# A change to a kernel

A Trainium2 kernel in raw Bass. Each change is traced through the code before it is run; then its result is given, and at the end why.

## The inputs

From the reference program:

~~~python
D_MODEL = 1024
BATCH = 1
SEQ = 256
DEPTH = 2
GRID_W = 64
CTX_LEN = 256
N_MIXERS = 3
MOD_CHUNKS = 6
NORM_EPS = 1e-6
SGU_CHUNK = 128
SGU_WIDTH = 2 * D_MODEL
SGU_GROUPS = 8
SGU_GROUP_DIM = SGU_WIDTH // SGU_GROUPS
POOL_WINDOWS = (2, 4, 8, 16)
POOL_WIDTH = D_MODEL
POOL_GROUPS = len(POOL_WINDOWS)
POOL_GROUP_DIM = POOL_WIDTH // POOL_GROUPS
HEAD_DIM = 128
N_Q_HEADS = D_MODEL // HEAD_DIM
N_KV_HEADS = 2
Q_PER_KV = N_Q_HEADS // N_KV_HEADS
AXIS_DIM = HEAD_DIM // 2
ROPE_THETA = 10000.0
ATTN_BLOCK = 128
PEER_HEADS = 8
PEER_KEYS = 128
PEER_EXPERTS = PEER_KEYS * PEER_KEYS
PEER_TOPK = 16
PEER_QDIM = 256
PEER_HALF = PEER_QDIM // 2
PEER_CHUNK = 128
kernel_name = 'hybrid_diffusion_sgu_pool_gqa_peer'
_drawn_inputs = setup_inputs
def setup_inputs(seed: int = 0) -> dict:
    key = jax.random.key(seed)
    ks = iter(jax.random.split(key, 32))
    def nrm(shape, scale):
        return jax.random.normal(next(ks), shape, jnp.float32) * scale
    d = D_MODEL
    n_sgu = len(range(0, DEPTH, N_MIXERS))
    n_pool = len(range(1, DEPTH, N_MIXERS))
    n_attn = len(range(2, DEPTH, N_MIXERS))
    qkv_w = (N_Q_HEADS + 2 * N_KV_HEADS) * HEAD_DIM
    return {
        'x': nrm((BATCH, SEQ, d), 1.0),
        'c': nrm((BATCH, d), 1.0),
        'ctx': nrm((BATCH, CTX_LEN, d), 1.0),
        'c_ctx': nrm((d,), 1.0),
        'ada_w': nrm((DEPTH, d, MOD_CHUNKS * d), 0.5 * d ** -0.5),
        'ada_b': nrm((DEPTH, MOD_CHUNKS * d), 0.02),
        'norm1_g': 1.0 + nrm((DEPTH, d), 0.05),
        'norm2_g': 1.0 + nrm((DEPTH, d), 0.05),
        'sgu_w_in': nrm((n_sgu, d, 2 * SGU_WIDTH), d ** -0.5),
        'sgu_v_gain': 1.0 + nrm((n_sgu, SGU_WIDTH), 0.05),
        'sgu_w_s': nrm((n_sgu, SGU_GROUPS, SGU_CHUNK, SGU_CHUNK), SGU_CHUNK ** -0.5),
        'sgu_b_s': 1.0 + nrm((n_sgu, SGU_GROUPS, SGU_CHUNK), 0.05),
        'sgu_w_out': nrm((n_sgu, SGU_WIDTH, d), SGU_WIDTH ** -0.5),
        'pool_w_in': nrm((n_pool, d, POOL_WIDTH), d ** -0.5),
        'pool_w_grp': nrm((n_pool, POOL_GROUPS, POOL_GROUP_DIM, POOL_GROUP_DIM), POOL_GROUP_DIM ** -0.5),
        'pool_scale': 1.0 + nrm((n_pool, POOL_WIDTH), 0.05),
        'pool_w_out': nrm((n_pool, POOL_WIDTH, d), POOL_WIDTH ** -0.5),
        'attn_w_qkv': nrm((n_attn, d, qkv_w), d ** -0.5),
        'attn_q_gain': 1.0 + nrm((n_attn, HEAD_DIM), 0.05),
        'attn_k_gain': 1.0 + nrm((n_attn, HEAD_DIM), 0.05),
        'attn_w_o': nrm((n_attn, N_Q_HEADS * HEAD_DIM, d), (N_Q_HEADS * HEAD_DIM) ** -0.5),
        'peer_w_q': nrm((DEPTH, d, PEER_HEADS * PEER_QDIM), d ** -0.5),
        'peer_k1': nrm((DEPTH, PEER_HEADS, PEER_KEYS, PEER_HALF), PEER_HALF ** -0.5),
        'peer_k2': nrm((DEPTH, PEER_HEADS, PEER_KEYS, PEER_HALF), PEER_HALF ** -0.5),
        'peer_u': nrm((DEPTH, PEER_EXPERTS, d), d ** -0.5),
        'peer_v': nrm((DEPTH, PEER_EXPERTS, d), PEER_HEADS ** -0.5),
        'final_gain': 1.0 + nrm((d,), 0.05),
    }
def setup_inputs(seed=0):
    import zlib
    import numpy as np
    out = dict(_drawn_inputs(seed))
    spreads = {}
    factors = {'norm2_g': 2.966, 'sgu_v_gain': 4.01, 'sgu_b_s': 4.168, 'pool_scale': 4.04}
    for name, (base, spread) in spreads.items():
        noise = np.random.default_rng([zlib.crc32(name.encode()), seed]).standard_normal(out[name].shape)
        drawn = base * np.exp(spread * noise) if base else spread * noise
        out[name] = __import__('jax').numpy.asarray(drawn.astype(out[name].dtype))
    for name, factor in factors.items():
        out[name] = (out[name] * factor).astype(out[name].dtype)
    return out
~~~

## The kernel

This version passes the check below. Parts that the changes do not touch are left out, as marked.

~~~python
from contextlib import ExitStack
import concourse.bass as bass
import numpy as np
from concourse import mybir
P = 128
D = 1024
KT = D // P
T = 256
TT = T // P
LAYERS = 2
CHUNKS = 6
EPS = 1e-6
SGU_W = 2048
SGU_FT = SGU_W // P
SGU_G = 8
HEADS = 8
KEYS = 128
TOPK = 16
HK = HEADS * TOPK
PG = 4
PAD = 8
EXP_TILES = KEYS
RAW = 4
BANKS = 4
HALF = 512
ADA_AT = 32
# ... lines 27 to 32 stand in the diff
BASE = {}
TOTAL = 0
for _name, _layer, _tiles in STREAM:
    BASE[_name, _layer] = TOTAL
    TOTAL += _tiles
def build(nc, xt_d, c_d, ada_d, adab_d, n1_d, n2_d, fg_d, w_in_d, vg_d, ws_d, bs_d, w_out_d, p_in_d, p_grp_d,
          ps_d, p_out_d, w_q_d, k1_d, k2_d, u_d, v_d, out_d):
    fp32, f32r, u32 = mybir.dt.float32, mybir.dt.float32r, mybir.dt.uint32
    ALU, ACT, AX = mybir.AluOpType, mybir.ActivationFunctionType, mybir.AxisListType
    ds = bass.ds
    stream_dram = {("w_v", 0): w_in_d[SGU_FT:2 * SGU_FT], ("w_u", 0): w_in_d[0:SGU_FT], ("w_out", 0): w_out_d, ("p_in", 1): p_in_d, ("p_out", 1): p_out_d}
    for layer in range(LAYERS):
        stream_dram["w_q", layer] = w_q_d[layer]
# ... lines 46 to 48 left out
    with ctx:
        def sb(name, shape, dt=fp32, at=None):
            return (at or ctx).enter_context(nc.sbuf_tensor(name, shape, dt))
        def sem(name):
            return ctx.enter_context(nc.semaphore(name))
        XT = sb("XT", [P, KT, T])
        raw = [sb(f"raw{s}", [P, KT * P]) for s in range(RAW)]
        wH = [sb(f"wH{s}", [P, HALF], f32r) for s in range(4)]
        wL = [sb(f"wL{s}", [P, HALF], f32r) for s in range(4)]
        with ExitStack() as one:
            hH = sb("hH", [P, KT, T], f32r, at=one)
            hL = sb("hL", [P, KT, T], f32r, at=one)
            gateH = [sb(f"gateH{x}", [P, T], f32r, at=one) for x in range(2)]
            gateL = [sb(f"gateL{x}", [P, T], f32r, at=one) for x in range(2)]
        with ExitStack() as one:
            oneA_v = [sb(f"oneA_v{x}", [P, GRP, BAND], at=one) for x in range(2)]
            sb("under_oneA_u", [P, 2 * KT * T - 2 * GRP * BAND], at=one)
            oneA_u = [sb(f"oneA_u{x}", [P, GRP, BAND], at=one) for x in range(2)]
        shared = sb("shared", [P, 2 * KT * T + 4 * T])
        oneB = [sb(f"oneB{x}", [P, GRP, KEYS]) for x in range(2)]
        mod = sb("mod", [P, LAYERS * CHUNKS * KT])
        adab = sb("adab", [P, LAYERS * CHUNKS * KT])
        n1 = sb("n1", [P, LAYERS * KT])
        n2 = sb("n2", [P, LAYERS * KT])
# ... lines 73 to 80 left out
        iota = sb("iota", [P, KEYS])
        iota_k = sb("iota_k", [P, TOPK])
# ... lines 83 to 86 left out
        ssum = sb("ssum", [P, TT])
        vstd = sb("vstd", [P, TT])
        ones = sb("ones", [P, 1])
        picks = sb("picks", [P, 3, 2 * GRP])
        sel = sb("sel", [P, 3, TT, HK])
        selT = sb("selT", [P, 3, T])
        with ExitStack() as mix:
            UV = sb("UV", [P, 32, T], at=mix)
            gH = sb("gH", [P, SGU_FT, T], f32r, at=mix)
            gL = sb("gL", [P, SGU_FT, T], f32r, at=mix)
            vtok = sb("vtok", [P, TT, SGU_W], at=mix)
            sq = sb("sq", [P, KT, T], at=mix)
            hf = sb("hf", [P, KT, T], at=mix)
            bs = sb("bs", [P, SGU_G, P], at=mix)
            ws = sb("ws", [P, SGU_G, P], at=mix)
            keys = sb("keys", [P, 2, HEADS, KEYS], at=mix)
            Z = sb("Z", [P, KT, PAD + T + PAD], at=mix)
        with ExitStack() as ad:
            sb("under_ada", [P, ADA_AT * T], at=ad)
            ada = [sb(f"ada{x}", [P, D], at=ad) for x in range(4)]
            acc = sb("acc", [P, 7, D], at=ad)
# ... lines 108 to 119 stand in the diff
            ex = sb("ex", [P, TT, HEADS, TOPK], at=tk)
            zsum = sb("zsum", [P, TT * HEADS], at=tk)
        with ExitStack() as rr:
            R = sb("R", [P, EXP_TILES, T], at=rr)
        with ExitStack() as oo:
            otok = sb("otok", [P, TT, D], at=oo)
        ring = [ctx.enter_context(nc.psum_tensor(f"ring{b}", [P, 512], fp32)) for b in range(BANKS)]
        O = [ctx.enter_context(nc.psum_tensor(f"O{b}", [P, 512], fp32)) for b in range(4)]
        s_first = sem("s_first")
        s_small = sem("s_small")
        s_const = sem("s_const")
        s_silu = sem("s_silu")
# ... lines 132 to 135 left out
        s_raw = [sem(f"s_raw{x}") for x in range(RAW)]
        s_h = sem("s_h")
        s_l0 = sem("s_l0")
        s_l1 = sem("s_l1")
        s_pe = sem("s_pe")
        s_bank_a = sem("s_bank_a")
        s_bank_v = sem("s_bank_v")
        s_res = sem("s_res")
# ... lines 144 to 160 left out
        s_sc = sem("s_sc")
        s_scc = sem("s_scc")
# ... lines 163 to 167 left out
        s_pick = sem("s_pick")
        s_one = sem("s_one")
        s_grid = sem("s_grid")
        s_gated = sem("s_gated")
        s_gH2 = sem("s_gH2")
        s_gL2 = sem("s_gL2")
# ... lines 174 to 177 left out
        s_late = sem("s_late")
        s_vstep = sem("s_vstep")
# ... lines 180 to 183 left out
        def score_bank(b, tt):
            return O[2 * (b % 2) + tt]
        def modcol(layer, chunk, j=0, n=KT):
# ... lines 187 to 197 left out
        ACT_EVACS = 32
        ACT_PER_LAYER = 16 + EXP_TILES
        @block.sync
        def _(sp):
            def load(src, base, i, s, first=False):
                if not first:
                    sp.wait_ge(s_l0, 4 * i + (base + s - 3))
                    sp.wait_ge(s_l1, 4 * i + (base + s - 3))
                tile = src[s] if first else src[ds(4 * i + s, 1)]
                sp.dma_start(raw[s][:, :], tile).then_inc(s_raw[s], 16)
            def load_ada(m, s, first=False):
                if not first:
                    sp.wait_ge(s_acc, m - 3)
                sp.dma_start(ada[s][:, :], ada_d[m] if isinstance(m, int) else ada_d[ds(m, 1)]).then_inc(s_ada[s], 16)
            for dst, src in small_loads[:FIRST]:
                sp.dma_start(dst, src).then_inc(s_first, 16)
            for s in range(4):
                load_ada(s, s, first=True)
            with sp.Fori(1, ADA_FRONT // 4) as i:
                for s in range(4):
                    load_ada(4 * i + s, s)
            for s in range(RAW):
                load(stream_dram["w_v", 0], 0, 0, s, first=True)
# ... lines 221 to 224 left out
            with sp.Fori(1, 16 // 4) as i:
# ... lines 226 to 228 left out
            with sp.Fori(0, (ADA_MLP - 16) // 4) as i:
# ... lines 230 to 232 left out
            with sp.Fori((ADA_MLP - 16) // 4, 16 // 4) as i:
                for s in range(4):
                    load(stream_dram["w_u", 0], W_U, i, s)
            for name, layer, tiles in STREAM[2:]:
                src, base = stream_dram[name, layer], BASE[name, layer]
                beside_ada = (name, layer) == ("v", 0)
                with sp.Fori(0, (ADA_FROM if beside_ada else tiles) // 4) as i:
                    for s in range(4):
                        load(src, base, i, s)
                if beside_ada:
                    with sp.Fori(ADA_FROM // 4, EXP_TILES // 4) as i:
# ... lines 244 to 249 left out
            sp.wait_ge(s_out, 64)
        @block.gpsimd
        def _(pool):
            pool.memset(ident[:, :], 0.0).then_inc(s_const, 1)
            pool.memset(mean_w[:, :], 1.0 / D).then_inc(s_const, 1)
            pool.memset(eps[:, :], EPS).then_inc(s_const, 1)
            pool.memset(ones[:, :], 1.0).then_inc(s_const, 1)
            pool.iota(iota[:, :], [[1, KEYS]], base=0, channel_multiplier=0,
                      allow_small_or_imprecise_dtypes=True).then_inc(s_const, 1)
            pool.iota(iota_k[:, :], [[1, TOPK]], base=0, channel_multiplier=0,
                      allow_small_or_imprecise_dtypes=True).then_inc(s_const, 1)
# ... lines 261 to 280 stand in the diff
                for half in range(2):
                    q = 8 * i + (2 * (base + s) + half)
                    if half == 0:
                        act.wait_ge(s_raw[s % RAW], 16 * i + (base + s) // 4 * 16 + 16)
                    if not (isinstance(q, int) and q < 4):
                        act.wait_ge(s_pe, q - 3)
                    nc.scalar.activation(wH[(2 * s + half) % 4][:, :], raw[s % RAW][:, half * HALF:half * HALF + HALF],
                                         ACT.Copy).then_inc(s_h, 1)
            def ahead(base, i, s):
                split_high(base, i, s + 2)
            def square(j):
                return nc.scalar.activation(sq[:, j, :], XT[:, j, :], ACT.Square).then_inc(s_sq, 1)
            def norm(n):
                act.wait_ge(s_ms, n + 1)
                nc.scalar.activation(std[:, :], O[0][:, 0:T], ACT.Sqrt, bias=eps[:, :]).then_inc(s_std, 1)
# ... lines 296 to 310 left out
            def gated_high(f, count):
                act.wait_ge(s_gf, count)
                nc.scalar.activation(gH[:, f, :], UV[:, SGU_FT + f, :], ACT.Copy).then_inc(s_gH, 1)
# ... lines 314 to 321 left out
            act.wait_ge(s_const, 7)
            norm(0)
            act.wait_ge(s_small, SMALL)
            for layer in range(LAYERS):
                if layer == 0:
                    warm()
                    with act.Fori(0, 16 // 4) as i:
                        for s in range(4):
                            ahead(W_V, i, s)
                            nc.scalar.activation(UV[:, ds(4 * i + (SGU_FT + s), 1), :], ring[s][:, 0:T], ACT.Gelu)\
                                .then_inc(s_bank_a, 1)
                    for t in range(16):
                        ahead(W_U, t // 4, t % 4)
                        nc.scalar.activation(UV[:, t, :], ring[t % 4][:, 0:T], ACT.Gelu).then_inc(s_bank_a, 1)
                        if t < 8:
                            c, f = t // 4, t % 4
                            act.wait_ge(s_vt, t + 1)
                            nc.scalar.activation(vtok[:, c, f * 512:f * 512 + 512], O[f][:, :], ACT.Copy)
# ... lines 340 to 392 left out
                act.wait_ge(s_gated, NGRP * (2 * layer + 1))
                def split_gated(i, s):
                    nc.scalar.activation(gateH[s % 2][:, :], R[:, ds(4 * i + s, 1), :].rearrange("p a t -> p (a t)"),
                                         ACT.Copy).then_inc(s_gH2, 1)
                split_gated(0, 0)
                last = BAND // 4 - 1
# ... lines 399 to 402 left out
                for s in range(4):
                    if s == 3:
                        act.wait_ge(s_gated, NGRP * (2 * layer + 2))
# ... lines 406 to 416 left out
                act.wait_ge(s_pe, 2 * (BASE["v", layer] + EXP_TILES))
                for tt in range(TT):
                    nc.scalar.activation(otok[:, tt, 0:512], O[2 * tt][:, :], ACT.Copy).then_inc(s_oc, 1)
                for j in range(KT):
                    act.wait_ge(s_res, KT * layer + j + 1)
# ... lines 422 to 424 left out
        def _(dve):
# ... lines 426 to 432 left out
            def low_first(base, i, s):
                dve.wait_ge(s_h, 8 * i + (2 * (base + s) + 1))
                nc.vector.tensor_tensor(wL[(2 * s) % 4][:, :], raw[s % RAW][:, 0:HALF],
                                        wH[(2 * s) % 4][:, :].bitcast(fp32), ALU.subtract).then_inc(s_l0, 1)
            def ahead(base, i, s):
                low_first(base, i, s + 2)
            def ada_tile(m, s, turn, chunk, k):
                dve.wait_ge(s_ada[s], 16 * turn)
                a, t, w = acc[:, chunk, :], ada[s][:, :], csT[:, k:k + 1]
                if k == 0:
                    nc.vector.tensor_scalar(a, t, w, None, ALU.mult).then_inc(s_acc, 1)
                else:
                    dve.wait_ge(s_acc, m)
                    nc.vector.scalar_tensor_tensor(a, t, w, a, ALU.mult, ALU.add).then_inc(s_acc, 1)
            def modulations(n, chunks, bank, norms):
                lo, hi = chunks[0] * KT, (chunks[-1] + 1) * KT
                dve.wait_ge(s_modp, n)
                last = step(nc.vector.tensor_tensor(mod[:, lo:hi], bank[:, 0:hi - lo], adab[:, lo:hi], ALU.add))
                after(last)
                for m in norms:
                    gain = (n1, n2)[m % 2]
                    last = step(nc.vector.scalar_tensor_tensor(gs[:, m, :], modcol(m // 2, 3 * (m % 2) + 1), 1.0,
# ... lines 455 to 457 left out
            def norm(n):
                dve.wait_ge(s_std, n + 1)
                after(step(nc.vector.reciprocal(rstd[:, :], std[:, :])))
                def scaled(p):
                    nc.vector.tensor_tensor(sq[:, 2 * p:2 * p + 2, :], XT[:, 2 * p:2 * p + 2, :],
                                            rstd[:, None, :].to_broadcast([P, 2, T]), ALU.mult).then_inc(s_xn, 1)
                def low(p):
                    dve.wait_ge(s_hH, 4 * n + p + 1)
                    nc.vector.tensor_tensor(hL[:, 2 * p:2 * p + 2, :], hf[:, 2 * p:2 * p + 2, :],
                                            hH[:, 2 * p:2 * p + 2, :].bitcast(fp32), ALU.subtract).then_inc(s_hin, 1)
# ... lines 468 to 496 left out
            for layer in range(LAYERS):
                if layer == 0:
# ... lines 499 to 502 left out
                    def gate_tile(f):
                        dve.wait_ge(s_mixed, f + 1)
                        g = f // (SGU_FT // SGU_G)
                        nc.vector.scalar_tensor_tensor(
                            hf[:, f % 8, :].rearrange("p (c t) -> p c t", c=TT),
                            O[f % 4][:, 0:T].rearrange("p (c t) -> p c t", c=TT), vg[:, f:f + 1],
                            bs[:, g:g + 1, :].to_broadcast([P, TT, P]), ALU.mult, ALU.add).then_inc(s_sv, 1)
# ... lines 510 to 514 left out
                    def gated_low(f):
                        dve.wait_ge(s_gH, f + 1)
                        nc.vector.tensor_tensor(gL[:, f, :], UV[:, SGU_FT + f, :], gH[:, f, :].bitcast(fp32),
                                                ALU.subtract).then_inc(s_gL, 1)
# ... lines 519 to 550 left out
                    for j in range(KT):
                        for s in range(2):
                            ahead(W_OUT, j // 2, 2 * (j % 2) + s)
                        dve.wait_ge(s_pe, 2 * (W_OUT + 2 * j + 2))
                        residual(0, 2, j, ring[j % 4]).then_inc(s_bank_v, 1)
                else:
                    base = BASE["p_in", 1]
                    W = PAD + T + PAD
                    lev = [hf[:, :, :].rearrange("p a b -> p (a b)")[:, a * 2 * W:(a + 1) * 2 * W]
                           .rearrange("p (c w) -> p c w", c=2) for a in range(2)]
                    place, hi_t, lo_t = UV[:, 12, :], UV[:, 13, :], UV[:, 14, :]
                    after(step(nc.vector.memset(Z[:, :, 0:PAD], 0.0)))
                    after(step(nc.vector.memset(Z[:, :, PAD + T:], 0.0)))
                    for j in range(KT):
                        ahead(base, j // 4, j % 4)
                        if j == 0:
                            step(nc.vector.tensor_scalar(UV[:, 12, 0:P], iota[:, :], 0.0, None, ALU.add))
                            after(step(nc.vector.tensor_scalar(UV[:, 12, P:T], iota[:, :], float(P), None, ALU.add)))
                        f = POOL_ORDER[j]
                        g = f // 2
                        if j % 2 == 0:
                            half = float(1 << g)
                            step(nc.vector.tensor_scalar(hi_t, place, half, float(T), ALU.add, ALU.min))
                            after(step(nc.vector.tensor_scalar(lo_t, place, -half, 0.0, ALU.add, ALU.max)))
                            after(step(nc.vector.tensor_tensor(hi_t, hi_t, lo_t, ALU.subtract)))
                            after(step(nc.vector.reciprocal(UV[:, 8 + g, :], hi_t)))
                        dve.wait_ge(s_pe, 2 * (base + j + 1))
                        nc.vector.tensor_copy(Z[:, f, PAD:PAD + T], ring[j % 4][:, 0:T]).then_inc(s_bank_v, 1)
# ... lines 579 to 584 left out
                        lo, hi, cur = 1, W - 1, 0
                        for m in range(1, g + 1):
                            r = 1 << (m - 1)
                            lo, hi = lo + r, hi - r
                            after(step(nc.vector.tensor_tensor(lev[1 - cur][:, :, lo:hi], lev[cur][:, :, lo - r:hi - r],
                                                               lev[cur][:, :, lo + r:hi + r], ALU.add)))
                            cur = 1 - cur
                        pooled = vtok[:, 0, 2 * g * T:(2 * g + 2) * T].rearrange("p (c t) -> p c t", c=2)
                        after(step(nc.vector.tensor_tensor(pooled, lev[cur][:, :, PAD:PAD + T],
                                                           UV[:, 8 + g:9 + g, :].to_broadcast([P, 2, T]), ALU.mult)))
                        nc.vector.tensor_tensor(pooled, pooled, z2[:, :, PAD:PAD + T], ALU.subtract).then_inc(s_pooled, 1)
                    def pooled_low(n):
                        f = POOL_ORDER[n]
                        dve.wait_ge(s_gH, SGU_FT + n + 1)
                        nc.vector.tensor_tensor(gL[:, f, :], UV[:, SGU_FT + f, :], gH[:, f, :].bitcast(fp32),
                                                ALU.subtract).then_inc(s_gL, 1)
                    for n, f in enumerate(POOL_ORDER):
                        dve.wait_ge(s_pg, n + 1)
                        nc.vector.tensor_scalar(UV[:, SGU_FT + f, :], pool_bank(n)[:, 0:T], ps[:, f:f + 1], None,
                                                ALU.mult).then_inc(s_gf, 1)
                        if n > 1:
                            pooled_low(n - 2)
                    pooled_low(KT - 2)
                    pooled_low(KT - 1)
                    base = BASE["p_out", 1]
                    for j in range(KT):
                        ahead(base, j // 4, j % 4)
# ... lines 612 to 626 stand in the diff
                    after(a)
# ... lines 628 to 645 stand in the diff
                            after(steps[0])
                            v = top_v[:, tt, :, :].rearrange("p (h s) k -> p h s k", s=2)
                            after(step(nc.vector.tensor_tensor(
                                C[:, :, :].rearrange("p h (a b) -> p h a b", a=TOPK),
                                v[:, :, 0, :, None].to_broadcast([P, HEADS, TOPK, TOPK]),
                                v[:, :, 1, None, :].to_broadcast([P, HEADS, TOPK, TOPK]), ALU.add)))
                        top16(C[:, h, :], best[:, tt, h, :], pos[:, tt, h, :])
                    elif n == 39:
                        after(steps[0])
                        flat = pos[:, :, :, :].rearrange("p t h k -> p t (h k)")
                        step(nc.vector.tensor_scalar(pos_ab[:, 0], flat, 4, None, ALU.logical_shift_right))
                        step(nc.vector.tensor_scalar(pos_ab[:, 1], flat, 15, None, ALU.bitwise_and))
                        b = best[:, :, :, :].rearrange("p t h k -> p (t h) k")
                        nc.vector.tensor_tensor(ex[:, :, :, :].rearrange("p t h k -> p (t h) k"), b,
                                                b[:, :, 0:1].to_broadcast([P, TT * HEADS, TOPK]),
                                                ALU.subtract).then_inc(s_diff, 1)
                        after(steps[0])
                    elif n == 40:
                        step(nc.vector.tensor_copy(ab[:, :, :, :], pos_ab[:, :, :, :]))
                        step(nc.vector.tensor_copy(top_f[:, :, :, :], top_i[:, :, :, :]))
                        after(steps[0])
                    elif n < 57:
                        tt, side, hh, odd = (n - 41) // 8, (n - 41) // 4 % 2, (n - 41) // 2 % 2, (n - 41) % 2
                        half = HK // 2
                        if not odd:
                            after(step(nc.vector.tensor_tensor(
                                M[:, :, :], ab[:, side, tt, hh * half:hh * half + half, None].to_broadcast([P, half, TOPK]),
                                iota_k[:, None, :].to_broadcast([P, half, TOPK]), ALU.is_equal)))
                            keys_of = top_f[:, tt, :, :].rearrange("p (h s) k -> p h s k", s=2)[:, 4 * hh:4 * hh + 4, side, None, :]
                            m4 = M[:, :, :].rearrange("p (h k) a -> p h k a", h=4)
                            after(step(nc.vector.tensor_tensor(m4, m4, keys_of.to_broadcast([P, 4, TOPK, TOPK]), ALU.mult)))
                        else:
                            after(step(nc.vector.tensor_reduce(sel[:, side, tt, hh * half:hh * half + half], M[:, :, :],
                                                               AX.X, ALU.add)))
                    else:
                        dve.wait_ge(s_exp, layer + 1)
                        b = best[:, :, :, :].rearrange("p t h k -> p (t h) k")
                        after(step(nc.vector.tensor_reduce(zsum[:, :], b, AX.X, ALU.add)))
                        after(step(nc.vector.reciprocal(zsum[:, :], zsum[:, :])))
# ... lines 685 to 712 stand in the diff
                    if n < 58:
                        topk_step(n)
                    if n == 62:
                        dve.wait_ge(s_selT, layer + 1)
                        for a in range(3):
# ... lines 718 to 758 stand in the diff
                for j in range(KT):
                    if j % 2 == 0:
                        dve.wait_ge(s_ot, layer * 4 + j // 2 + 1)
                    residual(layer, 5, j, ring[j // 2], j % 2).then_inc(s_res, 1)
                norm(2 * layer + 2)
        @block.tensor
        def _(pe):
            mm = nc.tensor.matmul
            def tile_product(base, i, s, bank, xH, xL, k0=0, first=True, last=True, pairs=None):
                for half in range(2):
                    pe.wait_ge((s_l0, s_l1)[half], 4 * i + (base + s + 1))
                    slot = (2 * s + half) % 4
                    for kk in range(4):
# ... lines 772 to 774 left out
                        a, b = wH[slot][:, kk * P:kk * P + P], wL[slot][:, kk * P:kk * P + P]
                        mm(bank[:, 0:T], a, xH[:, k0 + k, :], start=(first and k == 0), stop=False)
                        mm(bank[:, 0:T], a, xL[:, k0 + k, :], start=False, stop=False)
                        ins = mm(bank[:, 0:T], b, xH[:, k0 + k, :], start=False, stop=(last and k == KT - 1))
                    ins.then_inc(s_pe, 1)
            def stage(name, layer, emptied, before, lo=0, hi=None, norm_n=None):
                base = BASE[name, layer]
                tiles = {n: t for n, l, t in STREAM}[name]
                with pe.Fori(lo // 4, (tiles if hi is None else hi) // 4) as i:
                    for s in range(4):
                        pe.wait_ge(emptied, 4 * i + (before + s + 1))
                        tile_product(base, i, s, ring[s], hH, hL,
                                     pairs=(s_hin, 4 * norm_n) if norm_n is not None and s == 0 else None)
            def mean(n, j):
                pe.wait_ge(s_sq, KT * n + j + 1)
                ins = mm(O[0][:, 0:T], mean_w[:, :], sq[:, j, :], start=(j == 0), stop=(j == KT - 1))
# ... lines 791 to 799 left out
            def mix_tile(f):
                if f == 0:
                    pe.wait_ge(s_vn, TT)
                if f >= 4:
                    pe.wait_ge(s_sv, f - 3)
                for c in range(TT):
                    ins = mm(O[f % 4][:, c * P:c * P + P], vtok[:, c, f * P:f * P + P],
                             ws[:, f // (SGU_FT // SGU_G), :], start=True, stop=True)
                ins.then_inc(s_mixed, 1)
            def group_product(n):
# ... lines 810 to 813 left out
                wg = UV[:, 0:8, :].rearrange("p a b -> p (a b)")
# ... lines 815 to 819 left out
            def scores(layer, j):
                pe.wait_ge(s_bank_a, 4 + ACT_EVACS + ACT_PER_LAYER * layer + j + 1)
                b = j // 4
                if b > 1 and j % 4 == 0:
                    pe.wait_ge(s_scc, 8 * layer + 2 * (b - 1))
                for tt in range(TT):
                    ins = mm(score_bank(b, tt)[:, j % 4 * P:j % 4 * P + P], UV[:, j, tt * P:tt * P + P],
                             keys[:, j % 2, j // 2, :], start=True, stop=True)
                    if j % 4 == 3:
                        ins.then_inc(s_sc, 1)
            pe.wait_ge(s_const, 7)
# ... lines 831 to 835 left out
            for layer in range(LAYERS):
                if layer == 0:
                    stage("w_v", 0, s_bank_a, 0, norm_n=0)
                    for t in range(16):
# ... lines 840 to 851 left out
                        if t == 8:
                            pe.wait_ge(s_vc, 8)
                            modulations(3, ADA_FRONT + ADA_MLP, O[3])
# ... lines 855 to 861 left out
                    for j in range(KT):
# ... lines 863 to 865 left out
                        for kk in range(2):
                            if (j, kk) == (0, 1):
                                pe.wait_ge(s_gL, SGU_FT)
                            tile_product(W_OUT, j // 2, 2 * (j % 2) + kk, ring[j % 4], gH, gL, KT * kk,
                                         first=(kk == 0), last=(kk == 1))
                        if j > 1:
                            mean(1, j - 2)
                else:
                    for j in range(KT):
                        pe.wait_ge(s_bank_v, KT + j + 1)
                        tile_product(BASE["p_in", 1], j // 4, j % 4, ring[j % 4], hH, hL,
                                     pairs=(s_hin, 8) if j == 0 else None)
                        if j == 4:
                            pe.wait_ge(s_late, 48)
# ... lines 880 to 885 left out
                    for j in range(KT):
                        pe.wait_ge(s_bank_v, 2 * KT + j + 1)
                        tile_product(BASE["p_out", 1], j // 4, j % 4, ring[j % 4], gH, gL)
# ... lines 889 to 893 left out
                for t in range(17):
                    if t < 16:
                        pe.wait_ge(s_bank_a, ACT_EVACS + ACT_PER_LAYER * layer + t + 1)
                        tile_product(BASE["w_q", layer], t // 4, t % 4, ring[t % 4], hH, hL,
# ... lines 898 to 900 left out
                def grids(i, x, band):
                    pe.wait_ge(s_one, 2 * i + ((2 * layer + band) * NGRP + x + 1))
                    dst, oneA = (O, ring)[band][x], (oneA_u, oneA_v)[band][x]
                    for t in range(GRP):
                        ins = mm(dst[:, t * BAND:(t + 1) * BAND], oneB[x][:, t, :], oneA[:, t, :], start=True, stop=True)
                    ins.then_inc(s_grid, 1)
                before = ACT_EVACS + ACT_PER_LAYER * layer + 16
                stage("u", layer, s_bank_a, before, 0, 60)
                pe.wait_ge(s_sel, layer + 1)
                for a in range(3):
                    for tt in range(TT):
# ... lines 912 to 923 stand in the diff
                    for half in range(2):
                        pe.wait_ge((s_l0, s_l1)[half], 4 * i + (base + s + 1))
                        slot = (2 * s + half) % 4
                        for tt in range(TT):
                            o = O[2 * tt + half]
                            a = gateH[s % 2][:, tt * P:tt * P + P]
                            b = gateL[s % 2][:, tt * P:tt * P + P]
                            mm(o[:, :], a, wH[slot][:, :], start=first, stop=False)
                            mm(o[:, :], a, wL[slot][:, :], start=False, stop=False)
                            ins = mm(o[:, :], b, wH[slot][:, :], start=False, stop=last)
                        ins.then_inc(s_pe, 1)
                for s in range(4):
# ... lines 936 to 949 stand in the diff
                    values(31, s, last=(s == 3))
                if layer == 0:
                    pe.wait_ge(s_gated, 2 * NGRP)
                    modulations(7, ADA_FRONT + ADA_MLP + ADA_V, ring[3])
                    pe.wait_ge(s_mod, 3)
                pe.wait_ge(s_oc, 4 * (layer + 1))
                for j in range(KT):
                    for tt in range(TT):
                        ins = nc.tensor.transpose(ring[j // 2][:, (j % 2) * T + tt * P:(j % 2) * T + tt * P + P],
                                                  otok[:, tt, j * P:j * P + P], ident[:, :])
                    if j % 2:
# ... lines 961 to 967 left out
def kernel(**inputs):
# ... lines 969 to 973 left out
    arrays = {
        "xt": np.ascontiguousarray(a["x"][0].reshape(T, KT, P).transpose(2, 1, 0)),
        "c": cols(a["c"]),
        "ada": np.ascontiguousarray(a["ada_w"].reshape(LAYERS, KT, P, CHUNKS, D).transpose(0, 3, 1, 2, 4)
                                    .reshape(LAYERS * CHUNKS * KT, P, D)),
# ... lines 979 to 987 left out
        "p_in": tiles_of(a["pool_w_in"][0], 1)[POOL_ORDER],
# ... lines 989 to 992 left out
        "w_q": np.stack([tiles_of(a["peer_w_q"][i], 1) for i in range(LAYERS)]),
        "k1": np.ascontiguousarray(a["peer_k1"].transpose(0, 3, 1, 2)),
        "k2": np.ascontiguousarray(a["peer_k2"].transpose(0, 3, 1, 2)),
        "u": np.ascontiguousarray(a["peer_u"].reshape(LAYERS, EXP_TILES, P, KT, P).transpose(0, 1, 4, 3, 2)
                                  .reshape(LAYERS, EXP_TILES, P, KT * P)),
        "v": a["peer_v"].reshape(LAYERS, EXP_TILES, P, D),
# ... lines 999 to 1006 left out
~~~

## The check

Each version is built for the chip and then run in the instruction-level simulator with its race detector on. The run must end, and the outputs must be finite and agree with the reference within bounds. A version can fail by a data race, a semaphore race, a deadlock, NaN or inf, wrong values, a read of memory that it has not written, or a refusal by the build. The simulator fills memory that was never written with NaN and refuses most reads of bytes that still belong to an earlier tile.

## Change 1, to the kernel above

~~~diff
--- before.py
+++ after.py
@@ -27,6 +27,7 @@
 BAND = KEYS // 2
 GRP = 8
 NGRP = T // GRP
+PAIRS = NGRP // 2
 POOL_ORDER = [6, 7, 4, 5, 2, 3, 0, 1]
 STREAM = [("w_v", 0, 16), ("w_u", 0, 16), ("w_out", 0, 16), ("w_q", 0, 16), ("u", 0, EXP_TILES), ("v", 0, EXP_TILES),
           ("p_in", 1, 8), ("p_out", 1, 8), ("w_q", 1, 16), ("u", 1, EXP_TILES), ("v", 1, EXP_TILES)]
@@ -108,12 +109,12 @@
         with ExitStack() as tk:
             sb("under_topk", [P, 80 * T], at=tk)
             S = sb("S", [P, TT, 2 * HEADS, KEYS], at=tk)
-            C = sb("C", [P, HEADS, TOPK * TOPK], at=tk)
-            M = sb("M", [P, HK // 2, TOPK], at=tk)
             top_v = sb("top_v", [P, TT, 2 * HEADS, TOPK], at=tk)
             top_i = sb("top_i", [P, TT, 2 * HEADS, TOPK], u32, at=tk)
             top_f = sb("top_f", [P, TT, 2 * HEADS, TOPK], at=tk)
             best = sb("best", [P, TT, HEADS, TOPK], at=tk)
+            C = sb("C", [P, HEADS, TOPK * TOPK], at=tk)
+            M = sb("M", [P, HK // 2, TOPK], at=tk)
             pos = sb("pos", [P, TT, HEADS, TOPK], u32, at=tk)
             pos_ab = sb("pos_ab", [P, 2, TT, HK], u32, at=tk)
             ab = sb("ab", [P, 2, TT, HK], at=tk)
@@ -261,20 +262,38 @@
             pool.wait_ge(s_const, 6)
             pool.affine_select(out=ident[:, :], in_=ident[:, :], compare_op=ALU.not_equal, fill=1.0, base=0,
                                pattern=[[-1, P]], channel_multiplier=1).then_inc(s_const, 1)
-            def low_second(g, s):
-                pool.wait_ge(s_h, 2 * g + 2)
-                nc.gpsimd.tensor_tensor(wL[(2 * s + 1) % 4][:, :], raw[s][:, HALF:2 * HALF],
-                                        wH[(2 * s + 1) % 4][:, :].bitcast(fp32), ALU.subtract).then_inc(s_l1, 1)
-            with pool.Fori(0, BASE["p_in", 1] // 4) as i:
-                for s in range(4):
-                    low_second(4 * i + s, s)
-            pool.wait_ge(s_res, KT)
-            pool.dma_start(keys[:, 0], k1_d[1]).then_inc(s_late, 16)
-            pool.dma_start(keys[:, 1], k2_d[1]).then_inc(s_late, 16)
-            pool.dma_start(UV[:, 0:8, :], p_grp_d).then_inc(s_late, 16)
-            with pool.Fori(BASE["p_in", 1] // 4, TOTAL // 4) as i:
-                for s in range(4):
-                    low_second(4 * i + s, s)
+            def low_second(base, i, s):
+                slot = (2 * s + 1) % 4
+                pool.wait_ge(s_h, 8 * i + (2 * (base + s) + 2))
+                nc.gpsimd.tensor_tensor(wL[slot][:, :], raw[s % RAW][:, HALF:2 * HALF], wH[slot][:, :].bitcast(fp32),
+                                        ALU.subtract).then_inc(s_l1, 1)
+            def low_gated(layer, i, s):
+                pool.wait_ge(s_gH2, 4 * i + (layer * EXP_TILES + s + 1))
+                pool.wait_ge(s_const, 7)
+                nc.gpsimd.tensor_tensor(gateL[s % 2][:, :], R[:, ds(4 * i + s, 1), :].rearrange("p a t -> p (a t)"),
+                                        gateH[s % 2][:, :].bitcast(fp32), ALU.subtract).then_inc(s_gL2, 1)
+            low_second(0, 0, 0)
+            low_second(0, 0, 1)
+            for layer in range(LAYERS):
+                start, v = (0, BASE["p_in", 1])[layer], BASE["v", layer]
+                if layer == 1:
+                    pool.wait_ge(s_res, KT)
+                    pool.dma_start(keys[:, 0], k1_d[1]).then_inc(s_late, 16)
+                    pool.dma_start(keys[:, 1], k2_d[1]).then_inc(s_late, 16)
+                    pool.dma_start(UV[:, 0:8, :], p_grp_d).then_inc(s_late, 16)
+                with pool.Fori(start // 4, v // 4) as i:
+                    for s in range(4):
+                        low_second(0, i, s + 2)
+                low_gated(layer, 0, 0)
+                with pool.Fori(0, 31) as i:
+                    for s in range(4):
+                        low_gated(layer, i, s + 1)
+                        low_second(v, i, s + 2)
+                for s in range(4):
+                    if s < 3:
+                        low_gated(layer, 31, s + 1)
+                    if layer < LAYERS - 1 or s < 2:
+                        low_second(v, 31, s + 2)
         @block.scalar
         def _(act):
             def split_high(base, i, s):
@@ -612,15 +631,6 @@
                         dve.wait_ge(s_pe, 2 * (base + j + 1))
                         residual(1, 2, j, ring[j % 4]).then_inc(s_bank_v, 1)
                 norm(2 * layer + 1)
-                for t in range(16):
-                    ahead(BASE["w_q", layer], t // 4, t % 4)
-                    if t % 4 == 2 and t > 4:
-                        b = t // 4 - 1
-                        for tt in range(TT):
-                            dve.wait_ge(s_sc, 8 * layer + 2 * b + tt + 1)
-                            nc.vector.tensor_copy(S[:, tt, 4 * b:4 * b + 4, :],
-                                                  score_bank(b, tt)[:, :].rearrange("p (a n) -> p a n", a=4))\
-                                .then_inc(s_scc, 1)
                 def top16(values, out_v, out_i):
                     after(step(nc.vector.max(out_v[:, 0:8], values)))
                     a = step(nc.vector.max_index(out_i[:, 0:8], out_v[:, 0:8], values))
@@ -628,18 +638,27 @@
                     after(step(nc.vector.match_replace(values, out_v[:, 0:8], values, -3.0e38)))
                     after(step(nc.vector.max(out_v[:, 8:16], values)))
                     return step(nc.vector.max_index(out_i[:, 8:16], out_v[:, 8:16], values))
+                def fetch_scores(b):
+                    for tt in range(TT):
+                        dve.wait_ge(s_sc, 8 * layer + 2 * b + tt + 1)
+                        nc.vector.tensor_copy(S[:, tt, 4 * b:4 * b + 4, :],
+                                              score_bank(b, tt)[:, :].rearrange("p (a n) -> p a n", a=4))\
+                            .then_inc(s_scc, 1)
+                    dve.wait_ge(s_scc, 8 * layer + 2 * b + 2)
+                def best_keys(m):
+                    tt, j = m // 4 % 2, m // 8 * 4 + m % 4
+                    top16(S[:, tt, j, :], top_v[:, tt, j, :], top_i[:, tt, j, :])
+                for t in range(16):
+                    ahead(BASE["w_q", layer], t // 4, t % 4)
+                    if t % 4 == 2 and t > 4:
+                        fetch_scores(t // 4 - 1)
+                    if t > 6:
+                        best_keys(t - 7)
                 def topk_step(n):
                     if n == 0:
-                        for tt in range(TT):
-                            dve.wait_ge(s_sc, 8 * layer + 6 + tt + 1)
-                            nc.vector.tensor_copy(S[:, tt, 12:16, :],
-                                                  score_bank(3, tt)[:, :].rearrange("p (a n) -> p a n", a=4))\
-                                .then_inc(s_scc, 1)
-                        dve.wait_ge(s_scc, 8 * layer + 8)
-                    elif n < 23:
-                        for m in ((3 * (n - 1)) // 2, (3 * (n - 1)) // 2 + 1)[:1 + (n - 1) % 2]:
-                            if m < 32:
-                                top16(S[:, m // 16, m % 16, :], top_v[:, m // 16, m % 16, :], top_i[:, m // 16, m % 16, :])
+                        fetch_scores(3)
+                    if n < 23:
+                        best_keys(n + 9)
                     elif n < 39:
                         tt, h = (n - 23) // 8, (n - 23) % 8
                         if h == 0:
@@ -685,28 +704,46 @@
                         nc.vector.tensor_tensor(sel[:, 2, :, :].rearrange("p t (h k) -> p (t h) k", h=HEADS), b,
                                                 zsum[:, :, None].to_broadcast([P, TT * HEADS, TOPK]), ALU.mult)\
                             .then_inc(s_sel, 1)
-                def one_hots(slot, oneA, done):
-                    lo = GRP * slot
-                    for t in range(GRP):
-                        nc.vector.tensor_scalar(oneA[slot][:, t, :], iota[:, done:done + BAND],
-                                                picks[:, 0, lo + t:lo + t + 1], picks[:, 2, lo + t:lo + t + 1],
-                                                ALU.is_equal, ALU.mult)
-                    nc.vector.tensor_tensor(oneB[slot][:, :, :], iota[:, None, :].to_broadcast([P, GRP, KEYS]),
-                                            picks[:, 1, lo:lo + GRP, None].to_broadcast([P, GRP, KEYS]),
+                def rows_of_key1(x, oneA, lo):
+                    for t in range(GRP * x, GRP * x + GRP):
+                        nc.vector.tensor_scalar(oneA[x][:, t - GRP * x, :], iota[:, lo:lo + BAND], picks[:, 0, t:t + 1],
+                                                picks[:, 2, t:t + 1], ALU.is_equal, ALU.mult)
+                def rows_of_key2(x):
+                    nc.vector.tensor_tensor(oneB[x][:, :, :], iota[:, None, :].to_broadcast([P, GRP, KEYS]),
+                                            picks[:, 1, GRP * x:GRP * x + GRP, None].to_broadcast([P, GRP, KEYS]),
                                             ALU.is_equal).then_inc(s_one, 1)
-                def gate_step(i, s, band):
-                    before = (2 * layer + band) * NGRP
+                def multiply(i, x, band):
+                    dve.wait_ge(s_grid, 2 * i + ((2 * layer + band) * NGRP + x + 1))
+                    r = R[:, band * BAND:(band + 1) * BAND, ds(2 * GRP * i + GRP * x, GRP)]
+                    nc.vector.tensor_tensor(r, (O, ring)[band][x][:, :].rearrange("p (t n) -> p n t", t=GRP), r,
+                                            ALU.mult).then_inc(s_gated, 1)
+                def gate_step(i, s, band, first=False, last=False):
+                    oneA, lo = (oneA_u, oneA_v)[band], band * BAND
                     if s == 0:
+                        if not first or band or layer:
+                            dve.wait_ge(s_one, 2 * i + (2 * layer + band) * NGRP)
                         nc.vector.tensor_copy(picks[:, :, :], selT[:, :, ds(2 * GRP * i, 2 * GRP)]).then_inc(s_pick, 1)
-                        dve.wait_ge(s_pick, i + (before // 2 + 1))
-                    if s < 2:
-                        one_hots(s, (oneA_u, oneA_v)[band], band * BAND)
+                        dve.wait_ge(s_pick, i + ((2 * layer + band) * NGRP // 2 + 1))
+                        rows_of_key1(0, oneA, lo)
+                        if last:
+                            rows_of_key2(0)
+                    if s == 1:
+                        if not last:
+                            rows_of_key2(0)
+                        if not first:
+                            multiply(i - 1, 1, band)
+                        if last:
+                            rows_of_key1(1, oneA, lo)
+                            rows_of_key2(1)
                     if s == 2:
-                        for x in range(2):
-                            dve.wait_ge(s_grid, 2 * i + (before + x + 1))
-                            r = R[:, band * BAND:(band + 1) * BAND, ds(2 * GRP * i + GRP * x, GRP)]
-                            nc.vector.tensor_tensor(r, (O, ring)[band][x][:, :].rearrange("p (t n) -> p n t", t=GRP), r,
-                                                    ALU.mult).then_inc(s_gated, 1)
+                        if last:
+                            multiply(i, 0, band)
+                            multiply(i, 1, band)
+                        else:
+                            rows_of_key1(1, oneA, lo)
+                    if s == 3 and not last:
+                        rows_of_key2(1)
+                        multiply(i, 0, band)
                 base = BASE["u", layer]
                 for n in range(BAND):
                     ahead(base, n // 4, n % 4)
@@ -718,41 +755,41 @@
                             nc.vector.tensor_copy(selT[:, a, :], O[a][:, 0:T]).then_inc(s_selc, 1)
                         dve.wait_ge(s_selc, 3 * (layer + 1))
                 dve.wait_ge(s_bank_a, 4 + ACT_EVACS + ACT_PER_LAYER * layer + 16 + BAND)
-                with dve.Fori(0, NGRP // 2) as i:
+                for s in range(4):
+                    ahead(base + BAND, 0, s)
+                    gate_step(0, s, 0, first=True)
+                with dve.Fori(1, PAIRS - 1) as i:
                     for s in range(4):
                         ahead(base + BAND, i, s)
                         gate_step(i, s, 0)
-                def split_gated(i, s):
-                    dve.wait_ge(s_gH2, 4 * i + (layer * EXP_TILES + s + 1))
-                    nc.vector.tensor_tensor(gateL[s % 2][:, :], R[:, ds(4 * i + s, 1), :].rearrange("p a t -> p (a t)"),
-                                            gateH[s % 2][:, :].bitcast(fp32), ALU.subtract).then_inc(s_gL2, 1)
+                for s in range(4):
+                    ahead(base + BAND, PAIRS - 1, s)
+                    gate_step(PAIRS - 1, s, 0, last=True)
                 base = BASE["v", layer]
-                split_gated(0, 0)
                 dve.wait_ge(s_bank_a, 4 + ACT_EVACS + ACT_PER_LAYER * (layer + 1))
-                with dve.Fori(0, NGRP // 2) as i:
-                    for s in range(4):
-                        split_gated(i, s + 1)
+                for s in range(4):
+                    ahead(base, 0, s)
+                    gate_step(0, s, 1, first=True)
+                with dve.Fori(1, PAIRS - 1) as i:
+                    for s in range(4):
                         ahead(base, i, s)
                         gate_step(i, s, 1)
+                for s in range(4):
+                    ahead(base, PAIRS - 1, s)
+                    gate_step(PAIRS - 1, s, 1, last=True)
                 with dve.Fori(BAND // 4, (ADA_FROM if layer == 0 else 124) // 4) as i:
                     for s in range(4):
-                        split_gated(i, s + 1)
                         ahead(base, i, s)
                 if layer == 0:
                     for n in range(ADA_FROM, EXP_TILES):
-                        if n < EXP_TILES - 1:
-                            split_gated(n // 4, n % 4 + 1)
                         ahead(base, n // 4, n % 4)
                         t = n - ADA_FROM
                         m = ADA_FRONT + ADA_MLP + t
                         ada_tile(m, m % 4, m // 4 + 1, t // KT, t % KT)
                     modulations(3, tuple(range(5, 12)), ring[3], (2, 3))
                 else:
-                    for s in range(4):
-                        if s < 3:
-                            split_gated(31, s + 1)
-                        if s < 2:
-                            ahead(base, 31, s)
+                    for s in range(2):
+                        ahead(base, 31, s)
                 dve.wait_ge(s_pe, 2 * (base + EXP_TILES))
                 for tt in range(TT):
                     nc.vector.tensor_copy(otok[:, tt, 512:1024], O[2 * tt + 1][:, :]).then_inc(s_oc, 1)
@@ -912,12 +949,22 @@
                         ins = nc.tensor.transpose(O[a][:, tt * P:tt * P + P], sel[:, a, tt, :], ident[:, :])
                 ins.then_inc(s_selT, 1)
                 stage("u", layer, s_bank_a, before, 60, BAND)
-                with pe.Fori(0, NGRP // 2) as i:
+                def grid_step(i, s, band, first=False, last=False):
+                    if s == 0 and not first:
+                        grids(i - 1, 1, band)
+                    if s == (1 if last else 2):
+                        grids(i, 0, band)
+                    if s == 2 and last:
+                        grids(i, 1, band)
+                def banded(i, **place):
                     for s in range(4):
                         pe.wait_ge(s_bank_a, 4 * i + (before + BAND + s + 1))
                         tile_product(BASE["u", layer] + BAND, i, s, ring[s], hH, hL)
-                        if s in (1, 2):
-                            grids(i, s - 1, 0)
+                        grid_step(i, s, 0, **place)
+                banded(0, first=True)
+                with pe.Fori(1, PAIRS - 1) as i:
+                    banded(i)
+                banded(PAIRS - 1, last=True)
                 base = BASE["v", layer]
                 def values(i, s, first=False, last=False):
                     pe.wait_ge(s_gL2, 4 * i + (layer * EXP_TILES + s + 1))
@@ -936,14 +983,15 @@
                     values(0, s, first=(s == 0))
                     if s == 1:
                         pe.wait_ge(s_bank_a, 4 + ACT_EVACS + ACT_PER_LAYER * (layer + 1))
-                    if s in (1, 2):
-                        grids(0, s - 1, 1)
-                with pe.Fori(1, NGRP // 2) as i:
+                    grid_step(0, s, 1, first=True)
+                with pe.Fori(1, PAIRS - 1) as i:
                     for s in range(4):
                         values(i, s)
-                        if s in (1, 2):
-                            grids(i, s - 1, 1)
-                with pe.Fori(NGRP // 2, 31) as i:
+                        grid_step(i, s, 1)
+                for s in range(4):
+                    values(PAIRS - 1, s)
+                    grid_step(PAIRS - 1, s, 1, last=True)
+                with pe.Fori(PAIRS, 31) as i:
                     for s in range(4):
                         values(i, s)
                 for s in range(4):
~~~

### Trace

1. Hunks in order.
- `PAIRS = NGRP // 2` = 16.
- `C` and `M` move behind `best` in the `tk` overlay.
- Pool: `low_second` re-indexed to run two tiles ahead; new `low_gated` writes `gateL`, increments `s_gL2`.
- DVE: `fetch_scores`, `best_keys`; part of the top-16 work moves into the w_q loop.
- DVE: `one_hots` is split into `rows_of_key1`, `rows_of_key2`, `multiply`; `gate_step` gains `first`/`last`; `split_gated` removed.
- PE: `grid_step`, `banded`, and the v loop use the shifted schedule.

2. Overlay, in units of T floats. Mix: UV 0–32, gH 32–48, gL 48–64, vtok 64–80, sq 80–88, hf 88–96, bs 96–100, ws 100–104, keys 104–112, Z 112–120.5. New tk: S 80–96, top_v 96–98, top_i 98–100, top_f 100–102, best 102–103, C 103–111, M 111–115, pos onward as before, since the same total precedes it.
Do the early `best_keys` writes hit `keys`, which PE still reads? They touch S, top_v and top_i only, 80–100, below 104. The bytes under top_v/top_i are `bs`, read last by `gate_tile` on DVE itself. C covers keys, but its first write is at n = 23, after `fetch_scores(3)` waited `s_sc` for the last score matmuls. Closed by `dve.wait_ge(s_sc, 8 * layer + 2 * b + tt + 1)`. In layer 1 the key DMAs follow `pool.wait_ge(s_res, KT)`, later than every layer 0 use of C and M.

3. Does `best_keys` cover all 32 rows after their fetch? t = 7..15 gives m = 0..8; n = 0..22 gives m = 9..31. Row j = m//8*4 + m%4. m 0–7 is bank pair 0 (fetched at t = 6), m = 8 is j = 4 (fetched t = 10), m 16–23 is pair 2 (t = 14), m 24–31 is pair 3 (n = 0). `if n == 0` followed by `if n < 23` runs both at n = 0. The copy into S is completed by `dve.wait_ge(s_scc, 8 * layer + 2 * b + 2)`, which matters because the Trainium skill's VectorE page says the drain does not make a same-engine read-after-write safe. At n = 23 `after(steps[0])` covers top_v.

4. Pool tile count. BASE: v0 = 192, p_in = 320, v1 = 480, total 608, all multiples of 4. Warm: tiles 0, 1. Layer 0 loop i = 0..47 gives 2..193. Then steps n = 0..123 give v+2..v+125, the tail v+126..v+129 = 318..321. Layer 1 i = 80..119 gives 322..481, then up to 605, and the tail with `s < 2` gives 606, 607. Each tile once, in order; `s % RAW` and `(2 * s + 1) % 4` match the tile number. `low_gated` runs 0, then 1..124, then 125..127: 128 per layer.

5. Is wL free when `low_second` writes tile n+2? Its wait is on s_h 2(n+2)+2, and ACT issued that half only after `act.wait_ge(s_pe, q - 3)` = 2n+2, so PE finished tile n. Holds.

6. `low_gated` hazards. R is multiplied by DVE, ACT waits `s_gated`, then fills gateH and increments s_gH2, and Pool waits that: ordered. For gateL[(n+1)%2], the previous reader is PE tile n−1. The exact ACT interleaving in lines 399–416 is left out; with the s_pe wait of `split_high` on either side of `split_gated`, PE has at least tile n−1 done. PE itself waited s_gL2 for that tile, so Pool's read of gateH is finished as well. Operands are SBUF, fp32 minus fp32 into f32r, the form `low_second` already has; no PSUM, which GpSimd cannot reach.

7. oneA_u lies at 16T–20T of the shared area, exactly over gateH and gateL; oneA_v lies over hH. Does band 0 finish first? Its last `multiply` follows the last `s_grid`, and ACT writes gateH only after `act.wait_ge(s_gated, NGRP * (2 * layer + 1))`; Pool writes gateL after s_gH2. Layer 1's oneA_u follows `dve.wait_ge(s_pe, 2 * (base + EXP_TILES))`, which covers PE and, through s_gL2, Pool. oneA_v is written after the s_bank_a wait for all u tiles, so hH is no longer read.

8. Gate schedule, layer 0 band 0.
- i = 0: s0 picks and A0; s1 B0 (s_one 1); s2 A1; s3 B1 (s_one 2), multiply(0,0) on s_grid 1.
- i = 1: s0 wait s_one 2, new picks, A0 again: grids(0,0) was confirmed at the previous s3. s1 B0, then multiply(0,1) on s_grid 2; s2 writes A1 after it.
- i = 14: same, multiply(13,1) and multiply(14,0).
- i = 15: s0 A0, B0 (s_one 31); s1 multiply(14,1) on s_grid 30, A1, B1 (32); s2 multiply on 31 and 32.
Picks overwrite: `dve.wait_ge(s_one, 2 * i + ...)` covers both users. s_gated reaches 32 per band.
PSUM: grids(i,0) overwrites O[0] only after s_one from B0 of trip i, issued behind multiply(i−1,0). grids(i,1) follows B1, issued behind multiply(i−1,1). VectorE is strict FIFO by the Trainium skill's TensorE page.

9. PE order: grids(0,0) at (0,2), grids(0,1) at (1,0), …, grids(14,1) at (15,0), (15,0) at s1, (15,1) at s2. Could it lock? DVE at (i,3) needs the first half of tile 4i+5, which waits s_pe 8i+7, tile 4i+3 half 0, behind grids(i,0) only. grids(i,0) needs B0 from DVE (i,1), whose own `ahead` needs tile 4i+1. grids(i,1) at PE (i+1,0) needs DVE (i,3), already free. At (15,2), `ahead` needs half 0 of tile 62 of the band, which PE runs before grids(15,1); both multiplies then follow. No cycle.

10. Band 1's gate. ACT holds at s == 3 for s_gated 2·NGRP before row 64. DVE finishes at (15,2). PE values(15,2) needs `low_gated` 62 and `low_second` 62, Pool steps 61 and 60, both before Pool blocks on row 64 at step 63. Thus no lock. values(0,·) overwriting O[0]/O[1] is ordered through s_gL2, s_gH2 and s_gated. Ring[0] for band 1 is free by the s_bank_a wait at s == 1.

11. Dynamic `i - 1` feeds wait values and `ds`; `m - 3` on a loop expression is the same form. Sizes do not grow.

12. Nothing found fails. The riskiest new access is Pool's write of gateL over oneA_u's bytes, closed by ACT's s_gated wait ahead of s_gH2. The forecast is a pass, with residual doubt over the unseen ACT lines.

Verdict before the run: it passes the check (chance of passing: 88 in 100).

### Result

The version passed the check.

## Why change 1 passed

A near version failed with a data race:

~~~text
RaceCondition: Single-core race (core 0)
READ(keys) without proper synchronization with prior op WRITE(top_i) which is DVE instruction #194, but this READ is only synchronized with DVE instructions through #192.
Prior Instruction I-3397 : DVE MaxIndex wait:S[s_vstep]>=13 out=[dt.uint32@top_i_set+16:[[512, 128], [1, 8]]] in=[dt.float32@top_v_set+16:[[512, 128], [1, 8]], dt.float32@S_set+128:[[4096, 128], [1, 128]]]  update:S[s_vstep]++1
[cut]
~~~

From that version to this one:

~~~diff
--- before.py
+++ after.py
@@ -110,10 +110,10 @@
             sb("under_topk", [P, 80 * T], at=tk)
             S = sb("S", [P, TT, 2 * HEADS, KEYS], at=tk)
-            C = sb("C", [P, HEADS, TOPK * TOPK], at=tk)
-            M = sb("M", [P, HK // 2, TOPK], at=tk)
             top_v = sb("top_v", [P, TT, 2 * HEADS, TOPK], at=tk)
             top_i = sb("top_i", [P, TT, 2 * HEADS, TOPK], u32, at=tk)
             top_f = sb("top_f", [P, TT, 2 * HEADS, TOPK], at=tk)
             best = sb("best", [P, TT, HEADS, TOPK], at=tk)
+            C = sb("C", [P, HEADS, TOPK * TOPK], at=tk)
+            M = sb("M", [P, HK // 2, TOPK], at=tk)
             pos = sb("pos", [P, TT, HEADS, TOPK], u32, at=tk)
             pos_ab = sb("pos_ab", [P, 2, TT, HK], u32, at=tk)
@@ -721,4 +721,6 @@
                     oneA, lo = (oneA_u, oneA_v)[band], band * BAND
                     if s == 0:
+                        if not first or band or layer:
+                            dve.wait_ge(s_one, 2 * i + (2 * layer + band) * NGRP)
                         nc.vector.tensor_copy(picks[:, :, :], selT[:, :, ds(2 * GRP * i, 2 * GRP)]).then_inc(s_pick, 1)
                         dve.wait_ge(s_pick, i + ((2 * layer + band) * NGRP // 2 + 1))
~~~

The riskiest new thing is time: `if t > 6: best_keys(t - 7)` writes `top_v` and `top_i` while PE is still running `scores`, which reads `keys[:, j % 2, j // 2, :]`. In units of T floats, `keys` is 104–112.

With `C` and `M` ahead, as in the near version, `top_v` is 108–110 and `top_i` 110–112, inside `keys`. Its message is that overlap: `READ(keys)` unordered with a `MaxIndex` write to `top_i_set+16` whose input is `S_set+128`, the row j = 1, that is m = 1 at t = 8. Those bytes are side 1, head 4 of `keys`, so the reader is likely the score of j = 9 (the message does not name the PE instruction).

Here `top_v` and `top_i` precede `C` and sit at 96–100, over `bs`. `C` (103–111) and `M` (111–115) cover `keys`, but are first written at n = 23 and later, behind `fetch_scores(3)` and its `s_sc` waits. In the kernel before the change the old placement was safe because every `top16` followed those waits.

The rule comes from the message and the code: overlaid tensors need an ordering between accesses. The near version also lacked the added `s_one` wait; its message does not speak of that.

On a chip. No chip run of this version is shown, and a pass in the simulator leaves that open.

The trace in hindsight. The forecast was right. Step 2 decided it: recounted, S 80–96, `top_v` 96–98, `top_i` 98–100, `C` 103–111, and `keys` 104–112 agree, and "below 104" is the fact the near version lacked. Step 3's rows 0–8 and 9–31, step 4's tiles up to 607, and the counts in steps 8 to 10 also agree. No step that the verdict rests on is false; step 1 lists `multiply` among the pieces of `one_hots`, though the old code had that product in `gate_step`. Step 12 ranked `gateL` over `oneA_u` as riskiest, whereas the near run points at `top_i` and `keys`, already closed in step 2. Step 6 rested on the left-out ACT lines, as it said, and step 10 partly did. The pass settles that doubt for the simulator's ordering and shows no deadlock there.

To carry over. When work is moved earlier into a loop that overlaps another engine, recompute the byte ranges of overlaid tensors it writes, and check that the waits which used to precede those writes still do, or that no live tensor lies beneath.
